# A change to a kernel

A Trainium2 kernel in Tile for eight cores. Each change is traced through the code before it is run; then its result is given, and at the end why.

## The inputs

From the reference program:

~~~python
D_MODEL = 1024
BATCH = 1
SEQ = 512
DEPTH = 2
N_MIXERS = 2
N_HEADS = 16
HEAD_DIM = D_MODEL // N_HEADS
ATTN_WIDTH = N_HEADS * HEAD_DIM
Q_BLOCK = 128
POOL_WINDOWS = (2, 4, 8, 16)
N_POOL_GROUPS = len(POOL_WINDOWS)
POOL_GROUP_DIM = D_MODEL // N_POOL_GROUPS
D_FF = ((8 * D_MODEL // 3 + 255) // 256) * 256
N_ATTN_LAYERS = (DEPTH + 1) // 2
N_POOL_LAYERS = DEPTH // 2
EPS = 1e-6
kernel_name = "stickbreak_pool_interleaved_trunk"
_drawn_inputs = setup_float32
def setup_float32(seed: int = 0) -> dict:
    key = jax.random.key(0)
    ks = jax.random.split(key, 12)
    f32 = jnp.float32
    x = jax.random.normal(ks[0], (BATCH, SEQ, D_MODEL), f32)
    mix_norm = 1.0 + 0.02 * jax.random.normal(ks[1], (DEPTH, D_MODEL), f32)
    ffn_norm = 1.0 + 0.02 * jax.random.normal(ks[2], (DEPTH, D_MODEL), f32)
    attn_w_qkv = jax.random.normal(ks[3], (N_ATTN_LAYERS, D_MODEL, 3 * ATTN_WIDTH), f32) * D_MODEL ** -0.5
    attn_q_norm = 1.0 + 0.02 * jax.random.normal(ks[4], (N_ATTN_LAYERS, HEAD_DIM), f32)
    attn_k_norm = 1.0 + 0.02 * jax.random.normal(ks[5], (N_ATTN_LAYERS, HEAD_DIM), f32)
    attn_w_o = jax.random.normal(ks[6], (N_ATTN_LAYERS, ATTN_WIDTH, D_MODEL), f32) * ATTN_WIDTH ** -0.5
    pool_w = jax.random.normal(ks[7], (N_POOL_LAYERS, N_POOL_GROUPS, POOL_GROUP_DIM, POOL_GROUP_DIM), f32) * POOL_GROUP_DIM ** -0.5
    pool_scale = 1.0 + 0.02 * jax.random.normal(ks[8], (N_POOL_LAYERS, D_MODEL), f32)
    ffn_w_gu = jax.random.normal(ks[9], (DEPTH, D_MODEL, 2 * D_FF), f32) * D_MODEL ** -0.5
    ffn_w_down = jax.random.normal(ks[10], (DEPTH, D_FF, D_MODEL), f32) * D_FF ** -0.5
    return {"x": x, "mix_norm": mix_norm, "ffn_norm": ffn_norm,
            "attn_w_qkv": attn_w_qkv, "attn_q_norm": attn_q_norm, "attn_k_norm": attn_k_norm,
            "attn_w_o": attn_w_o, "pool_w": pool_w, "pool_scale": pool_scale,
            "ffn_w_gu": ffn_w_gu, "ffn_w_down": ffn_w_down}
def setup_float32(seed=0):
    import zlib
    import numpy as np
    out = dict(_drawn_inputs(seed))
    spreads = {}
    factors = {'mix_norm': 2.856,
     'ffn_norm': 3.239,
     'attn_q_norm': 8.0,
     'attn_k_norm': 8.0,
     'pool_scale': 5.133}
    for name, (base, spread) in spreads.items():
        noise = np.random.default_rng([zlib.crc32(name.encode()), seed]).standard_normal(out[name].shape)
        drawn = base * np.exp(spread * noise) if base else spread * noise
        out[name] = __import__('jax').numpy.asarray(drawn.astype(out[name].dtype))
    for name, factor in factors.items():
        out[name] = (out[name] * factor).astype(out[name].dtype)
    return out
def setup_inputs():
    return {k: jnp.asarray(v).astype(jnp.bfloat16) for k, v in setup_float32(0).items()}
~~~

## The kernel

This version passes the check below. Parts that the changes do not touch are left out, as marked.

~~~python
import numpy as np
import ml_dtypes
from concourse import mybir, bass
BF = mybir.dt.bfloat16
F16 = mybir.dt.float16
F32 = mybir.dt.float32
ALU = mybir.AluOpType
AF = mybir.ActivationFunctionType
GROUPS = [list(range(8))]
P = 128
D = 1024
S = 512
NC_ = 8
H = 2
T = S // H
OWN = T // NC_
HALO = 16
NB = OWN // 16 + 1
FF = 2816
FC = FF // NC_
FT = [(0, 128), (128, 128), (256, 96)]
EPS = 1e-6
I32 = mybir.dt.int32
RSQRT_MAGIC = 0x5F3759DF
RS_LEAD = -5.0 / 16.0
WINDOWS = (2, 4, 8, 16)
PIECES = [(0, 512), (512, 768), (768, 1024)]
def input_shard_spec():
    core = ("core_a", "core_b", "hbm")
    return {
        "attn_w_o": (None, core, None),
        "ffn_w_down": (None, core, None),
    }
def _bf_consts():
    ident = np.eye(128, dtype=np.float32)
    k = np.arange(128)
    upper = (k[:, None] > k[None, :]).astype(np.float32)
    block = ((k[:, None] // 64) == (k[None, :] // 64)).astype(np.float32) / 64.0
    masks = [(k[:, None] < (64 * h + np.arange(64))[None, :]).astype(np.float32) for h in range(2)]
    sel = (k[:, None] % 16 == np.arange(16)[None, :]).astype(np.float32)
    sel32 = []
    for b in range(2):
        m = np.zeros((128, 32), np.float32)
        m[:, 16 * b:16 * b + 16] = sel
        sel32.append(m)
    return np.concatenate([ident, upper, block, *masks, sel, *sel32], axis=1)
def _core_tables():
    out = np.zeros((NC_, NB * 16, H * 4 * OWN + 1), np.float32)
    for c in range(NC_):
        for h in range(H):
            t = h * T + c * OWN + np.arange(OWN)
            k = h * T + c * OWN - HALO + np.arange(NB * 16)
            for g, w in enumerate(WINDOWS):
                d = t[None, :] - k[:, None]
                m = ((d >= 0) & (d < w)) / np.minimum(t + 1, w)[None, :] - (d == 0)
                out[c, :, (h * 4 + g) * OWN:(h * 4 + g + 1) * OWN] = RS_LEAD * m
        out[c, :, -1] = 0.0 if c == 0 else 1.0
    return out.reshape(NC_ * NB * 16, -1)
def kernel(tc, ins, outs):
    nc = tc.nc
    x = ins["x"]
    cst_np = _bf_consts()
    W = cst_np.shape[1]
    cst_d = nc.inline_tensor(cst_np.astype(ml_dtypes.bfloat16), name="cst_bf")
    tab_np = _core_tables()
    TW = tab_np.shape[1]
# ... lines 67 to 69 left out
    ENG = mybir.EngineType
    with (
        tc.sbuf_pool(name="sb", bufs=1) as sb,
        tc.sbuf_pool(name="wk", bufs=2) as wk,
        tc.psum_pool(name="ps", bufs=1) as ps,
        tc.manual_schedule(engines={ENG.PE, ENG.Activation, ENG.DVE}),
    ):
        x_sb = wk.tile([P, 4, D], BF, name="x_sb", tag="big")
        def load_x(b):
            nc.sync.dma_start(out=x_sb[:, b, :], in_=x[0, b * 128:(b + 1) * 128, :])
        load_x(0)
        load_x(1)
        cst = sb.tile([P, W], BF, name="cst")
        nc.scalar.dma_start(out=cst[:, 0:128], in_=cst_d[:, 0:128])
        ident = cst[:, 0:128]
        upper = cst[:, 128:256]
        blk64 = cst[:, 256:384]
        msk = [cst[:, 384 + 64 * h:448 + 64 * h] for h in range(2)]
        sel = cst[:, 512:528]
        sel32 = [cst[:, 528 + 32 * b:560 + 32 * b] for b in range(2)]
        prm = sb.tile([44, P], BF, name="prm")
        nc.scalar.dma_start(out=prm[0:16, :], in_=ins["mix_norm"][:, :].rearrange("l (c p) -> (l c) p", p=P))
        nc.scalar.dma_start(out=prm[16:32, :], in_=ins["ffn_norm"][:, :].rearrange("l (c p) -> (l c) p", p=P))
        for r, name in ((32, "attn_q_norm"), (33, "attn_k_norm")):
            nc.gpsimd.dma_start(out=prm[r:r + 1, :].rearrange("o (i d) -> o i d", i=2), in_=ins[name][:, :].unsqueeze(1).broadcast_to([1, 2, 64]))
        nc.scalar.preload_act_table_set("natural_log_exp_and_others")
        wraw = wk.tile([P, 8, 384], BF, name="wraw", tag="big")
        wqkv = sb.tile([P, 8, 384], F16, name="wqkv")
        wsrc = ins["attn_w_qkv"][0].rearrange("(c p) e -> p c e", p=P)
        for i in range(3):
            nc.sync.dma_start(out=wraw[:, :, i * 128:(i + 1) * 128], in_=wsrc[:, :, bass.ds(pid * 128 + i * 1024, 128)])
            if i == 0:
                load_x(2)
                load_x(3)
            if i == 1:
                nc.sync.dma_start(out=cst[:, 128:W], in_=cst_d[:, 128:W])
        xres = [sb.tile([NB * 16, D], BF, name=f"xres{h}") for h in range(H)]
        tab = sb.tile([NB * 16, TW], F32, name="tab")
        nc.sync.dma_start(out=tab[:], in_=tab_d[bass.ds(pid * (NB * 16), NB * 16), :])
        wo = sb.tile([P, D], BF, name="wo")
        nc.sync.dma_start(out=wo[:], in_=ins["attn_w_o"][0])
        for h in range(H):
            nc.sync.dma_start(out=xres[h][HALO:, :], in_=x[0, bass.ds(pid * OWN + h * T, OWN), :])
            if h == 0:
                prev = ((pid + 7) % 8) * OWN + (OWN - HALO)
            else:
                prev = pid * OWN + (h * T - HALO)
            nc.sync.dma_start(out=xres[h][0:HALO, :], in_=x[0, bass.ds(prev, HALO), :])
        wgu = [sb.tile([P, 8, 2 * FC], BF, name=f"wgu{l}") for l in range(2)]
        wdn = [sb.tile([P, 3, D], BF, name=f"wdn{l}") for l in range(2)]
        wp_raw = wk.tile([P, 8, 256], BF, name="wp_raw", tag="big")
        wp = sb.tile([P, 8, 256], F16, name="wp")
        psc = sb.tile([P, D], BF, name="psc")
        def ffn_pieces(l):
            src = ins["ffn_w_gu"][l].rearrange("(c p) f -> p c f", p=P)
            res = []
            for g in range(2):
                for q in range(2):
                    res.append((wgu[l][:, 4 * q:4 * q + 4, g * FC:(g + 1) * FC], src[:, 4 * q:4 * q + 4, bass.ds(pid * FC + g * FF, FC)]))
            res.append((wdn[l][:, 0:2, :], ins["ffn_w_down"][l, 0:256, :].rearrange("(k p) d -> p k d", p=P)))
            res.append((wdn[l][0:96, 2, :], ins["ffn_w_down"][l, 256:352, :]))
            return res
        for o, i_ in ffn_pieces(0):
            nc.sync.dma_start(out=o, in_=i_)
        nc.sync.dma_start(out=wp_raw[:], in_=ins["pool_w"][0].rearrange("g (k p) e -> p (g k) e", p=P))
        nc.sync.dma_start(out=psc[:], in_=ins["pool_scale"][:, :].broadcast_to([P, D]))
        later = ffn_pieces(1)
        def load_later(inst):
            o, i_ = later.pop(0)
            dma = nc.sync.dma_start(out=o, in_=i_)
            tc.add_manual_dep(dma.ins, inst.ins.name, mybir.DependencyInfo(mybir.DependencyClass.Sync, mybir.DependencyReason.DATA), reason="keep the queues free")
        ones = sb.tile([P, S], BF, name="ones")
        nc.vector.memset(ones[:], 1.0)
        oned = sb.tile([P, P], BF, name="oned")
        nc.vector.memset(oned[:], 1.0 / D)
        epst = sb.tile([P, 1], F32, name="epst")
        nc.vector.memset(epst[:], EPS)
        WB = NB * 16
        xr_bank = [ps.tile([P, 512], F32, name=f"xr{h}") for h in range(H)]
        xr = [t[:, 0:8 * WB].rearrange("p (c t) -> p c t", c=8) for t in xr_bank]
        def keep_clock(n):
            for _ in range(n):
                nc.tensor.matmul(xr_bank[1][:], lhsT=ones[:, 0:128], rhs=ones[:], start=True, stop=True, skip_group_check=True)
        keep_clock(7)
        def rsqrt_act(out, in_, bias=0.0):
            nc.scalar.activation(out, in_, AF.Ln, bias=bias)
            return nc.scalar.activation(out, out, AF.Exp, scale=-0.5)
        ss = sb.tile([P, 4], F32, name="ss")
        xT = sb.tile([P, 8, S], BF, name="xT")
        def load_block(b):
            junk = wk.tile([P, D], BF, name="junk")
            nc.scalar.activation(junk[:], x_sb[:, b, :], AF.Square, accum_out=ss[:, b:b + 1])
            t_ps = ps.tile([P, 8, P], BF, name="t_ps", tag="mm", bufs=6)
            for c in range(8):
                nc.tensor.transpose(t_ps[:, c, :], x_sb[:, b, c * 128:(c + 1) * 128], ident)
            nc.vector.tensor_copy(xT[:, :, b * 128:(b + 1) * 128], t_ps[:])
        for b in range(2):
            load_block(b)
        prm_ps = ps.tile([P, 44], BF, name="prm_ps", tag="mm", bufs=6)
        nc.tensor.transpose(prm_ps[:, 0:34], prm[0:34, :], ident[0:34, 0:34])
        prc = sb.tile([P, 34], F32, name="prc")
        nc.vector.tensor_copy(prc[:], prm_ps[:, 0:34])
        gmix = [prc[:, 8 * l:8 * l + 8] for l in range(2)]
        gsc = sb.tile([P, 32], F32, name="gsc")
        gmix1s = gsc[:, 8:16]
        gffns = [gsc[:, 16 + 8 * l:24 + 8 * l] for l in range(2)]
        qg = sb.tile([P, 2], F32, name="qg")
        nc.vector.memset(qg[:], 0.0)
        kg = prc[:, 33:34]
        def scale_w(eng, i):
            for c in range(8):
                cs = slice(i * 128, (i + 1) * 128)
                eng.tensor_scalar(wqkv[:, c, cs], wraw[:, c, cs], gmix[0][:, c:c + 1], None, op0=ALU.mult)
        ms = sb.tile([P, 4], F32, name="ms")
        rx = sb.tile([P, 4], F32, name="rx")
        epsb = sb.tile([P, 4, P], BF, name="epsb")
        pq = [ps.tile([P, S], F32, name="pq", tag="mm", bufs=6) for _ in range(2)]
        pm_ = [ps.tile([P, S], F32, name="pm", tag="mm", bufs=6) for _ in range(2)]
        qT = [sb.tile([P, S], F16, name=f"qT{i}") for i in range(2)]
        kT = sb.tile([P, S], F16, name="kT")
        sqq = [wk.tile([P, S], BF, name="sqq") for i in range(2)]
        rq = [wk.tile([P, S], F32, name="rq") for i in range(2)]
        def proj(i, cs):
            for c in cs:
                nc.tensor.matmul(pq[i][:], lhsT=wqkv[:, c, i * 128:(i + 1) * 128], rhs=xT[:, c, :], start=c == 0, stop=c == 7)
        def mean_eps(i):
            for b in range(4):
                nc.tensor.matmul(pm_[i][:, b * 128:(b + 1) * 128], lhsT=epsb[:, b, :], rhs=ident, start=b == 0, stop=False, skip_group_check=True)
        def mean_sq(i, cs):
            nc.tensor.matmul(pm_[i][:, cs], lhsT=blk64, rhs=sqq[i][:, cs], start=False, stop=True, skip_group_check=True)
        scale_w(nc.vector, 0)
        load_block(2)
        load_block(3)
        nc.vector.tensor_scalar(ms[:], ss[:], 1.0 / D, EPS, op0=ALU.mult, op1=ALU.add)
        rsqrt_act(rx[:], ms[:])
        for hd in range(2):
            r = slice(64 * hd, 64 * hd + 64)
            nc.vector.tensor_scalar(qg[r, hd:hd + 1], prc[r, 32:33], 0.125, None, op0=ALU.mult)
        for b in range(4):
            nc.gpsimd.tensor_scalar(epsb[:, b, :], ones[:, 0:128], ms[:, b:b + 1], EPS, op0=ALU.mult, op1=ALU.mult)
        scale_w(nc.vector, 1)
        nc.gpsimd.tensor_scalar(gsc[:], prc[:, 0:32], RS_LEAD, None, op0=ALU.mult)
        pv = ps.tile([P, 4, 128], F32, name="pv", tag="mm", bufs=6)
        def proj_v(b):
            for c in range(8):
                nc.tensor.matmul(pv[:, b, :], lhsT=xT[:, c, b * 128:(b + 1) * 128], rhs=wqkv[:, c, 256:384],
                                 start=b == 0 and c == 0, stop=b == 3 and c == 7, skip_group_check=True)
        allc = slice(0, S)
        half = [slice(0, 256), slice(256, 512)]
        for cs in half:
            for c in range(8):
                nc.tensor.matmul(pq[0][:, cs], lhsT=wqkv[:, c, 0:128], rhs=xT[:, c, cs], start=c == 0 and cs.start == 0, stop=c == 7,
                                 skip_group_check=True)
        nc.scalar.activation(sqq[0][:], pq[0][:], AF.Square)
        proj(1, range(0, 3))
        mean_eps(0)
        mean_sq(0, allc)
        rsqrt_act(rq[0][:], pm_[0][:])
        for hd in range(2):
            nc.vector.scalar_tensor_tensor(qT[hd][:], pq[0][:], qg[:, hd:hd + 1], rq[0][:], op0=ALU.mult, op1=ALU.mult)
        scale_w(nc.vector, 2)
        proj(1, range(3, 8))
        mean_eps(1)
        for cs in half:
            nc.scalar.activation(sqq[1][:, cs], pq[1][:, cs], AF.Square)
        proj_v(0)
        for cs in half:
            mean_sq(1, cs)
        for cs in half:
            rsqrt_act(rq[1][:, cs], pm_[1][:, cs])
            nc.vector.scalar_tensor_tensor(kT[:, cs], pq[1][:, cs], kg, rq[1][:, cs], op0=ALU.mult, op1=ALU.mult)
        for b in range(1, 4):
            proj_v(b)
        v_sb = sb.tile([P, 4, 128], BF, name="v_sb")
        def evac_v():
            for b in range(4):
                nc.vector.tensor_scalar(v_sb[:, b, :], pv[:, b, :], rx[:, b:b + 1], None, op0=ALU.mult)
        nc.vector.tensor_scalar(xres[0][0:HALO, :], xres[0][0:HALO, :], tab[0:HALO, TW - 1:TW], None, op0=ALU.mult)
        recv = [[sb.tile([P, NB if e < 2 else NB - 1, D], BF, name=f"recv{e}{h}") for h in range(H)] for e in range(3)]
        hall = [[sb.tile([P, 2, NC_, 4, OWN], BF, name=f"hall{e}{h}") for h in range(H)] for e in range(2)]
        oall = [sb.tile([P, 2, D], BF, name=f"oall{h}") for h in range(H)]
        shared = [t[:] for e in recv for t in e] + [t[:] for e in hall for t in e] + [t[:] for t in oall]
        with tc.collective(replica_groups=GROUPS, shared_outs=shared, sems=19 * H) as cc:
            sem = iter(cc.sems)
            def exchange(out, in_, **kw):
                s = next(sem)
                inc = cc.remote_dma_broadcast_einops(out, in_, remote_sem=s, **kw)
                cc.wait_inc(s, inc, acquire=[out])
            clock = [0.0]
            arrival = {}
            def scatter(e, h, b, src):
                exchange(recv[e][h][:, b, :], src, rearrange="R (S j) c -> S (R j) c", sizes=dict(S=8))
                arrival[e, h, b] = clock[0] + 2.75
            def evac(i, out, in_):
                if i % 2 == 0:
                    nc.vector.tensor_copy(out, in_)
                else:
                    nc.scalar.activation(out, in_, AF.Copy)
            def new_padded(name, k, h):
                t = sb.tile([P, k, 128 * (NB - 1) + HALO], BF, name=f"{name}{h}")
                return t
            def block_cols(t, k, rows, b):
                if b == 0:
                    return t[0:rows, k, 128 * (NB - 2):128 * (NB - 1)]
                if b == NB - 1:
                    return t[0:rows, k, 128 * (NB - 2) + HALO:]
                return t[0:rows, k, 128 * (b - 1):128 * b]
            OFF = [0, 256, 448, 576]
            NQ = [256, 192, 128, 64]
            def mask(t, h):
                for o, st in ((0, 256), (448, 128)):
                    v = t[:, o:o + 64 + st].rearrange("p (i q) -> p i q", q=64)[:, ::st // 64, :]
                    nc.vector.tensor_tensor(v, v, msk[h].unsqueeze(1).broadcast_to([P, 2, 64]), op=ALU.mult)
            class Att:
                pass
            def att_z(h):
                t = Att()
                t.a = wk.tile([P, 2, 640], BF, name="a_sb")
                t.sp = wk.tile([P, 2, 640], BF, name="sp")
                t.z = []
                one = None
                if h:
                    one = ps.tile([P, 2, 192], F32, name="z1", tag="mm", bufs=6)
                for hd in range(2):
                    z0 = ps.tile([P, 448], F32, name="z0", tag="mm", bufs=6)
                    z1 = one[:, hd, :] if h else ps.tile([P, 192], F32, name="z1", tag="mm", bufs=6)[:]
                    t.z.append((z0[:], z1))
                    qv = qT[hd].rearrange("p (b q) -> p b q", b=4)
                    for i in range(4):
                        zt, o = (z0, OFF[i]) if i < 2 else (z1, OFF[i] - 448)
                        nc.tensor.matmul(zt[:, o:o + NQ[i]], lhsT=kT[:, i * 128:(i + 1) * 128], rhs=qv[:, i:4, 64 * h:64 * h + 64],
                                         start=i == 0 or (i == 2 and (hd == 0 or h == 0)), stop=i % 2 == 1, skip_group_check=True)
                return t
            def att_sp(t, h, hd):
                for zt, o, w in ((t.z[hd][0], 0, 448), (t.z[hd][1], 448, 192)):
                    nc.scalar.activation(t.sp[:, hd, o:o + w], zt, AF.Softplus)
                mask(t.sp[:, hd], h)
            def att_spn(t, hd):
                for zt in t.z[hd]:
                    nc.scalar.activation(zt, zt, AF.Softplus, scale=-1.0)
            def exp_table():
                nc.scalar.preload_act_table_set("natural_log_exp_and_others")
            def att_tail(t, hd):
                for i in range(4):
                    zt, o = (t.z[hd][0], OFF[i]) if i < 2 else (t.z[hd][1], OFF[i] - 448)
                    nc.tensor.matmul(zt[:, o:o + NQ[i]], lhsT=upper, rhs=t.sp[:, hd, OFF[i]:OFF[i] + NQ[i]],
                                     start=False, stop=i == 3, skip_group_check=True)
                    for k in range(i + 1, 4):
                        nc.tensor.matmul(zt[:, o + NQ[i] - NQ[k]:o + NQ[i]], lhsT=ones[:, 0:128], rhs=t.sp[:, hd, OFF[k]:OFF[k] + NQ[k]],
                                         start=False, stop=k == 3, skip_group_check=True)
            def att_exp(t, h, hd):
                nc.scalar.activation(t.a[:, hd, 0:448], t.z[hd][0], AF.Exp, scale=-1.0)
                nc.scalar.activation(t.a[:, hd, 448:640], t.z[hd][1], AF.Exp, scale=-1.0)
                mask(t.a[:, hd], h)
            def att_av(t, h, prev):
                po = ps.tile([P, 256], F32, name="po", tag="mm", bufs=6)
                for hd in range(2):
                    for i in range(4):
                        nc.tensor.matmul(po[64 * hd:64 * hd + 64, 256 - NQ[i]:256], lhsT=v_sb[:, i, 64 * hd:64 * hd + 64],
                                         rhs=t.a[:, hd, OFF[i]:OFF[i] + NQ[i]], start=i == 0, stop=i == 3, skip_group_check=True)
                ot = new_padded("oT", 1, h)
                pov = po.rearrange("p (k s b j) -> p b s j k", k=4, s=8, b=2)
                for b in range(2):
                    dst = block_cols(ot, 0, P, b + 1).rearrange("p (s j k) -> p s j k", s=8, j=4)
                    nc.vector.tensor_copy(dst, pov[:, b])
                fill_pad(ot, prev)
                return ot
            def attn_out(h, ot, b, engs):
                part = wk.tile([P, D], BF, name="part", bufs=4)
                for c in range(2):
                    pd = ps.tile([P, 512], F32, name="pd", tag="mm", bufs=6)
                    nc.tensor.matmul(pd[:], lhsT=block_cols(ot, 0, P, b), rhs=wo[:, c * 512:(c + 1) * 512], start=True, stop=True)
                    evac(engs[c], part[:, c * 512:(c + 1) * 512], pd[:])
                scatter(0, h, b, part[:])
            def fill_pad(t, prev):
                pad = t[:, :, 128 * (NB - 2):128 * (NB - 2) + HALO]
                if prev is None:
                    nc.vector.memset(pad, 0.0)
                else:
                    nc.vector.tensor_copy(pad, prev[:, :, 128 * (NB - 1):])
            def start_residual(h):
                for c in range(8):
                    nc.tensor.matmul(xr[h][:, c, :], lhsT=xres[h][:, c * 128:(c + 1) * 128], rhs=ident[0:WB, 0:WB],
                                     start=c == 0, stop=False, skip_group_check=True)
            def fold(e, h, b):
                for c in range(8):
                    nc.tensor.matmul(xr[h][:, c, 16 * b:16 * b + 16], lhsT=recv[e][h][:, b, c * 128:(c + 1) * 128], rhs=sel,
                                     start=False, stop=False, skip_group_check=True)
            def mean_square(h, sq, w, slot):
                pm = xr_bank[h][:, 8 * WB + slot:8 * WB + slot + w]
                for c in range(8):
                    nc.tensor.matmul(pm, lhsT=oned[:], rhs=sq[:, c, :], start=False, stop=c == 7, skip_group_check=True)
                return pm
            def rsqrt_dve(pm, w, rows=P, between=()):
                y, xx, t, e_ = (wk.tile([rows, w], F32, name=f"{n}{w}") for n in ("y", "xx", "t", "e"))
# ... lines 365 to 379 left out
            def scaled(xg, h, g, lo):
                w = WB - lo
                def piece(k):
                    ks = slice(2 * k, 2 * k + 2)
                    return lambda: nc.vector.tensor_tensor(xg[:, ks], xr[h][:, ks, lo:], g[:, ks].unsqueeze(2).broadcast_to([P, 2, w]), op=ALU.mult)
                return [piece(k) for k in range(4)]
            def bcols(g, w):
                return g.unsqueeze(2).broadcast_to([P, 8, w])
            def brows(r, w):
                return r.unsqueeze(1).broadcast_to([P, 8, w])
            def gather(e, h, xg, r):
                hn = sb.tile([P, 8, OWN], BF, name=f"hn{e}{h}")
                for k in range(2):
                    ks = slice(4 * k, 4 * k + 4)
                    nc.vector.tensor_tensor(hn[:, ks], xg[:, ks], r[:].unsqueeze(1).broadcast_to([P, 4, OWN]), op=ALU.mult)
                    exchange(hall[e][h][:, k], hn[:, ks], repeat="R p c t -> S p R c t")
            acts = {}
            def ffn(l, h):
                act = acts[l, h] = new_padded(f"act{l}_", 3, h)
                inst = [None]
                def gate_up(pg, m, g, k):
                    f0, fn = FT[m]
                    for c in range(4):
                        inst[0] = nc.tensor.matmul(pg[0:fn, g, :], lhsT=wgu[l][:, 4 * k + c, g * FC + f0:g * FC + f0 + fn], rhs=hall[l][h][:, k, :, c, :],
                                                   start=g == 0 and k == 0 and c == 0, stop=g == 1 and k == 1 and c == 3, skip_group_check=True)
                def hidden(pg, m):
                    fn = FT[m][1]
                    si = wk.tile([P, T], BF, name="si")
                    nc.scalar.activation(si[0:fn], pg[0:fn, 0, :], AF.Silu)
                    sv = si.rearrange("p (s b j) -> p b s j", s=8, b=NB - 1)
                    uv = pg[:, 1, :].rearrange("p (s b j) -> p b s j", s=8, b=NB - 1)
                    for b in range(1, NB):
                        dst = block_cols(act, m, fn, b).rearrange("p (s j) -> p s j", s=8)
                        nc.vector.tensor_tensor(dst, sv[0:fn, b - 1], uv[0:fn, b - 1], op=ALU.mult)
                def new_pg():
                    return ps.tile([P, 2, T], F32, name="pg", tag="mm", bufs=6)
# ... lines 416 to 437 left out
                def down(pd, b, c, ms_):
                    for m in ms_:
                        fn = FT[m][1]
                        nc.tensor.matmul(pd[:], lhsT=block_cols(act, m, fn, b), rhs=wdn[l][0:fn, m, c * 512:(c + 1) * 512], start=m == 0, stop=m == 2)
                def new_pd():
                    return ps.tile([P, 512], F32, name="pd", tag="mm", bufs=6)
                if l == 0:
                    for b in (1, 2, 0):
                        part = wk.tile([P, D], BF, name="part", bufs=4)
# ... lines 447 to 455 left out
                else:
                    for i, (lo, hi) in enumerate(PIECES):
                        pds = [new_pd(), new_pd()]
                        for ms_ in ((0, 1), (2,)):
                            for b in (1, 2):
# ... lines 461 to 463 left out
                                if ms_ == (2,):
                                    part = wk.tile([P, 512], BF, name="parth", bufs=4)
# ... lines 466 to 469 left out
                        yield 0.0
            def fill_pad_rows(t, prev):
                for rows, ks in ((P, slice(0, 2)), (96, slice(2, 3))):
                    pad = t[0:rows, ks, 128 * (NB - 2):128 * (NB - 2) + HALO]
                    if prev is None:
                        nc.vector.memset(pad, 0.0)
                    else:
                        nc.vector.tensor_copy(pad, prev[0:rows, ks, 128 * (NB - 1):])
            def after_attention(h):
                sq = wk.tile([P, 8, OWN], BF, name="sq")
                for b in (1, 2):
                    yield arrival[0, h, b]
                    cs = slice(16 * b, 16 * b + 16)
                    fold(0, h, b)
                    nc.scalar.activation(sq[:, :, 16 * b - 16:16 * b], xr[h][:, :, cs], AF.Square)
                    clock[0] += 0.2
                yield clock[0] + 0.5
                pm = mean_square(h, sq, OWN, 0)
                clock[0] += 0.2
                xg = wk.tile([P, 8, OWN], F32, name="xg")
                gather(0, h, xg, rsqrt_dve(pm, OWN, between=scaled(xg, h, gffns[0], HALO)))
                yield clock[0] + 2.6
                fold(0, h, 0)
                clock[0] += 0.2
                yield clock[0] + 0.6
            x3s = {}
            def pool_layer(h):
                sq = wk.tile([P, 8, WB], BF, name="sqp")
                xg = wk.tile([P, 8, WB], BF, name="xgp")
                for b in (1, 2, 0):
                    yield arrival[1, h, b]
                    cs = slice(16 * b, 16 * b + 16)
                    fold(1, h, b)
                    nc.scalar.activation(sq[:, :, cs], xr[h][:, :, cs], AF.Square)
                    clock[0] += 0.2
                yield clock[0] + 0.55
                pm = xr_bank[h][0:WB, 8 * WB + OWN:8 * WB + OWN + 1]
                for c in range(8):
                    nc.tensor.matmul(pm, lhsT=sq[:, c, :], rhs=oned[:, 0:1], start=False, stop=c == 7, skip_group_check=True)
                r = rsqrt_dve(pm, 1, WB, scaled(xg, h, gmix[1], 0))
                clock[0] += 0.2
                yield clock[0] + 1.4
                xt_ps = ps.tile([WB, 8, P], BF, name="xt_ps", tag="mm", bufs=6)
                for c in range(8):
                    nc.tensor.transpose(xt_ps[:, c, :], xg[:, c, :], ident)
                xt = wk.tile([WB, 8, P], BF, name="xt")
                nc.scalar.copy(xt[:], xt_ps[:])
                mix = wk.tile([WB, 4, OWN], BF, name="mix")
                nc.vector.tensor_scalar(mix.rearrange("p g t -> p (g t)"), tab[:, h * 4 * OWN:(h + 1) * 4 * OWN], r[:], None, op0=ALU.mult)
                clock[0] += 0.5
                yield clock[0] + 1.0
                pp_ps = ps.tile([P, 8, OWN], F32, name="pp_ps", tag="mm", bufs=6)
                for c in range(8):
                    nc.tensor.matmul(pp_ps[:, c, :], lhsT=xt[:, c, :], rhs=mix[:, c // 2, :], start=c == 0, stop=c == 7, skip_group_check=True)
                pp = wk.tile([P, 8, OWN], BF, name="pp")
                nc.vector.tensor_copy(pp[:], pp_ps[:])
                clock[0] += 0.3
                yield clock[0] + 0.75
                for g in range(4):
                    for ec in range(2):
                        for k in range(2):
                            nc.tensor.matmul(xr[h][:, 2 * g + ec, HALO:], lhsT=wp[:, 2 * g + k, ec * 128:(ec + 1) * 128], rhs=pp[:, 2 * g + k, :],
                                             start=False, stop=False, skip_group_check=True)
                sq = wk.tile([P, 8, OWN], BF, name="sq")
                nc.scalar.activation(sq[:], xr[h][:, :, HALO:], AF.Square)
                clock[0] += 0.45
                yield clock[0] + 0.65
                pm = mean_square(h, sq, OWN, OWN + WB)
                clock[0] += 0.2
                xg = wk.tile([P, 8, OWN], F32, name="xg")
                gather(1, h, xg, rsqrt_dve(pm, OWN, between=scaled(xg, h, gffns[1], HALO)))
                yield clock[0] + 3.0
                x3b = sb.tile([P, 8, OWN], BF, name=f"x3b_{h}")
                nc.vector.tensor_copy(x3b[:], xr[h][:, :, HALO:])
                x3s[h] = x3b
                yield clock[0] + 1.2
            def finish(h):
                yield clock[0] + 1.0
                ot = sb.tile([OWN, D], BF, name=f"ofin{h}")
                pfs = [ps.tile([OWN, hi - lo], F32, name="pf", tag="mm", bufs=6) for lo, hi in PIECES]
                for (lo, hi), pf in zip(PIECES, pfs):
                    for c in range(lo // 128, hi // 128):
                        nc.tensor.matmul(pf[:, c * 128 - lo:c * 128 - lo + 128], lhsT=x3s[h][:, c, :], rhs=ident, start=c * 128 == lo, stop=False, skip_group_check=True)
                clock[0] += 0.5
                dst = outs[0][0, h * T:(h + 1) * T, :].rearrange("(r b j) c -> b r j c", r=8, b=2)
                for i, ((lo, hi), pf) in enumerate(zip(PIECES, pfs)):
                    for b in range(2):
                        yield arrival[2, h, b, i]
                        nc.tensor.matmul(pf[:], lhsT=sel32[b], rhs=recv[2][h][:, b, lo:hi], start=False, stop=b == 1, skip_group_check=True)
                        clock[0] += 0.15
                    evac(i, ot[:, lo:hi], pf[:])
                    exchange(oall[h][:, :, lo:hi], ot[:, lo:hi], repeat="R (b j) c -> S (R j) b c", sizes=dict(b=2))
                    for b in range(2):
                        eng = nc.scalar if h == H - 1 and i == len(PIECES) - 1 and b else nc.sync
                        eng.dma_start(out=dst[b][:, :, lo:hi], in_=oall[h][:, b, lo:hi])
                yield clock[0]
            def out_b(ot):
                for b in (1, 2, 0):
                    attn_out(1, ot, b, (0, 1))
                    clock[0] += 0.5
                    yield clock[0] + 0.2
                yield from after_attention(1)
            chains = []
            def step(ch):
                clock[0] = max(clock[0], ch[0])
                try:
                    ch[0] = next(ch[1])
                except StopIteration:
                    chains.remove(ch)
            def poll():
                while any(ch[0] <= clock[0] for ch in chains):
                    step(min((ch for ch in chains if ch[0] <= clock[0]), key=lambda ch: ch[0]))
            def launch(gen):
                ch = [clock[0], gen]
                chains.append(ch)
                return ch
            def drain(ch):
                while ch in chains:
                    step(min(chains, key=lambda c: c[0]))
            def run(bulk, then, at):
                made = None
                for n, dur in enumerate(bulk):
                    clock[0] += dur
                    if n == at:
                        made = launch(then)
                    poll()
                return made
            t0 = att_z(0)
            start_residual(0)
            evac_v()
            for hd in range(2):
                att_sp(t0, 0, hd)
                att_spn(t0, hd)
                keep_clock(1)
                att_tail(t0, hd)
            exp_table()
            t1 = None
            for hd in range(2):
                att_exp(t0, 0, hd)
            keep_clock(1)
            t1 = att_z(1)
            ots = [att_av(t0, 0, None)]
            keep_clock(1)
            clock[0] = 100.0
            attn_out(0, ots[0], 1, (0, 1))
            clock[0] += 0.5
            attn_out(0, ots[0], 2, (0, 1))
            clock[0] += 0.5
            attn_out(0, ots[0], 0, (0, 0))
            clock[0] += 0.5
            att_sp(t1, 1, 0)
            keep_clock(1)
            chA = launch(after_attention(0))
            step(chA)
            step(chA)
            att_spn(t1, 0)
            keep_clock(1)
            step(chA)
            step(chA)
            att_sp(t1, 1, 1)
            att_spn(t1, 1)
            att_tail(t1, 0)
            att_tail(t1, 1)
            exp_table()
            for hd in range(2):
                att_exp(t1, 1, hd)
            keep_clock(4)
            ot1 = att_av(t1, 1, ots[0])
            start_residual(1)
            clock[0] += 2.5
            for k in range(2):
                nc.vector.tensor_tensor(wp.rearrange("p (g k) e -> p g k e", k=2)[:, :, k, :], wp_raw.rearrange("p (g k) e -> p g k e", k=2)[:, :, k, :],
                                        psc.rearrange("p (g e) -> p g e", g=4), op=ALU.mult)
            chB = launch(out_b(ot1))
            pA = run(ffn(0, 0), pool_layer(0), 12)
            drain(chB)
            pB = run(ffn(0, 1), pool_layer(1), 12)
            drain(pA)
# ... lines 648 to 653 left out
~~~

## The check

Each version is built for the chip and then run in the instruction-level simulator with its race detector on. The run must end, and the outputs must be finite and agree with the reference within bounds. A version can fail by a data race, a semaphore race, a deadlock, NaN or inf, wrong values, a read of memory that it has not written, or a refusal by the build. The simulator fills memory that was never written with NaN and refuses most reads of bytes that still belong to an earlier tile. Tile gives a tile its slot at its first write; tiles of one tag take their slots in the order in which the code first writes them, while other ready work may be reordered; a deadlock over slots is found when the kernel is built.

## Change 1, to the kernel above

~~~diff
--- before.py
+++ after.py
@@ -77,8 +77,8 @@
         x_sb = wk.tile([P, 4, D], BF, name="x_sb", tag="big")
         def load_x(b):
             nc.sync.dma_start(out=x_sb[:, b, :], in_=x[0, b * 128:(b + 1) * 128, :])
-        load_x(0)
-        load_x(1)
+        for b in range(4):
+            load_x(b)
         cst = sb.tile([P, W], BF, name="cst")
         nc.scalar.dma_start(out=cst[:, 0:128], in_=cst_d[:, 0:128])
         ident = cst[:, 0:128]
@@ -96,12 +96,10 @@
         wraw = wk.tile([P, 8, 384], BF, name="wraw", tag="big")
         wqkv = sb.tile([P, 8, 384], F16, name="wqkv")
         wsrc = ins["attn_w_qkv"][0].rearrange("(c p) e -> p c e", p=P)
-        for i in range(3):
+        KQV = (1, 0, 2)
+        for i in KQV:
             nc.sync.dma_start(out=wraw[:, :, i * 128:(i + 1) * 128], in_=wsrc[:, :, bass.ds(pid * 128 + i * 1024, 128)])
             if i == 0:
-                load_x(2)
-                load_x(3)
-            if i == 1:
                 nc.sync.dma_start(out=cst[:, 128:W], in_=cst_d[:, 128:W])
         xres = [sb.tile([NB * 16, D], BF, name=f"xres{h}") for h in range(H)]
         tab = sb.tile([NB * 16, TW], F32, name="tab")
@@ -147,24 +145,30 @@
         WB = NB * 16
         xr_bank = [ps.tile([P, 512], F32, name=f"xr{h}") for h in range(H)]
         xr = [t[:, 0:8 * WB].rearrange("p (c t) -> p c t", c=8) for t in xr_bank]
-        def keep_clock(n):
-            for _ in range(n):
-                nc.tensor.matmul(xr_bank[1][:], lhsT=ones[:, 0:128], rhs=ones[:], start=True, stop=True, skip_group_check=True)
-        keep_clock(7)
+        def keep_clock(n, start=False):
+            for i in range(2 * n):
+                nc.tensor.matmul(xr_bank[1][:, 256:512], lhsT=ones[:, 0:128], rhs=ones[:, 0:256], start=start and i == 0, stop=True, skip_group_check=True)
+        keep_clock(7, True)
         def rsqrt_act(out, in_, bias=0.0):
             nc.scalar.activation(out, in_, AF.Ln, bias=bias)
             return nc.scalar.activation(out, out, AF.Exp, scale=-0.5)
         ss = sb.tile([P, 4], F32, name="ss")
         xT = sb.tile([P, 8, S], BF, name="xT")
-        def load_block(b):
+        def square(b):
             junk = wk.tile([P, D], BF, name="junk")
             nc.scalar.activation(junk[:], x_sb[:, b, :], AF.Square, accum_out=ss[:, b:b + 1])
+        def turn(b):
             t_ps = ps.tile([P, 8, P], BF, name="t_ps", tag="mm", bufs=6)
             for c in range(8):
                 nc.tensor.transpose(t_ps[:, c, :], x_sb[:, b, c * 128:(c + 1) * 128], ident)
-            nc.vector.tensor_copy(xT[:, :, b * 128:(b + 1) * 128], t_ps[:])
+            dst = xT[:, :, b * 128:(b + 1) * 128]
+            if b == 2:
+                nc.scalar.copy(dst, t_ps[:])
+            else:
+                nc.vector.tensor_copy(dst, t_ps[:])
         for b in range(2):
-            load_block(b)
+            square(b)
+            turn(b)
         prm_ps = ps.tile([P, 44], BF, name="prm_ps", tag="mm", bufs=6)
         nc.tensor.transpose(prm_ps[:, 0:34], prm[0:34, :], ident[0:34, 0:34])
         prc = sb.tile([P, 34], F32, name="prc")
@@ -173,9 +177,9 @@
         gsc = sb.tile([P, 32], F32, name="gsc")
         gmix1s = gsc[:, 8:16]
         gffns = [gsc[:, 16 + 8 * l:24 + 8 * l] for l in range(2)]
-        qg = sb.tile([P, 2], F32, name="qg")
-        nc.vector.memset(qg[:], 0.0)
-        kg = prc[:, 33:34]
+        qg = prc[:, 32:33]
+        kg = sb.tile([P, 2], F32, name="kg")
+        nc.vector.memset(kg[:], 0.0)
         def scale_w(eng, i):
             for c in range(8):
                 cs = slice(i * 128, (i + 1) * 128)
@@ -183,65 +187,82 @@
         ms = sb.tile([P, 4], F32, name="ms")
         rx = sb.tile([P, 4], F32, name="rx")
         epsb = sb.tile([P, 4, P], BF, name="epsb")
-        pq = [ps.tile([P, S], F32, name="pq", tag="mm", bufs=6) for _ in range(2)]
-        pm_ = [ps.tile([P, S], F32, name="pm", tag="mm", bufs=6) for _ in range(2)]
-        qT = [sb.tile([P, S], F16, name=f"qT{i}") for i in range(2)]
-        kT = sb.tile([P, S], F16, name="kT")
-        sqq = [wk.tile([P, S], BF, name="sqq") for i in range(2)]
-        rq = [wk.tile([P, S], F32, name="rq") for i in range(2)]
-        def proj(i, cs):
+        turn(2)
+        turn(3)
+        square(2)
+        square(3)
+        keep_clock(2)
+        qT = [sb.tile([P, 4, 64], F16, name=f"qT{h}") for h in range(H)]
+        kT = [sb.tile([P, S], F16, name=f"kT{hd}") for hd in range(2)]
+        sqk = wk.tile([P, S], BF, name="sqk")
+        sqq = [wk.tile([P, T], BF, name="sqq") for h in range(H)]
+        rk = wk.tile([P, S], F32, name="rk")
+        rq = [wk.tile([P, T], F32, name="rq") for h in range(H)]
+        pk = ps.tile([P, S], F32, name="pk", tag="mm", bufs=6)
+        pqa = ps.tile([P, T], F32, name="pqa", tag="mm", bufs=6)
+        pq = [pqa[:], xr_bank[1][:, 0:T]]
+        xTh = xT.rearrange("p c (b h q) -> p c b h q", b=4, h=2)
+        def proj_k(cs):
             for c in cs:
-                nc.tensor.matmul(pq[i][:], lhsT=wqkv[:, c, i * 128:(i + 1) * 128], rhs=xT[:, c, :], start=c == 0, stop=c == 7)
-        def mean_eps(i):
+                nc.tensor.matmul(pk[:], lhsT=wqkv[:, c, 128:256], rhs=xT[:, c, :], start=c == 0, stop=c == 7)
+        def proj_q(h, cs):
+            for c in cs:
+                nc.tensor.matmul(pq[h], lhsT=wqkv[:, c, 0:128], rhs=xTh[:, c, :, h, :], start=c == 0, stop=c == 7, skip_group_check=True)
+        def mean_eps(pm, w, o):
             for b in range(4):
-                nc.tensor.matmul(pm_[i][:, b * 128:(b + 1) * 128], lhsT=epsb[:, b, :], rhs=ident, start=b == 0, stop=False, skip_group_check=True)
-        def mean_sq(i, cs):
-            nc.tensor.matmul(pm_[i][:, cs], lhsT=blk64, rhs=sqq[i][:, cs], start=False, stop=True, skip_group_check=True)
-        scale_w(nc.vector, 0)
-        load_block(2)
-        load_block(3)
-        nc.vector.tensor_scalar(ms[:], ss[:], 1.0 / D, EPS, op0=ALU.mult, op1=ALU.add)
-        rsqrt_act(rx[:], ms[:])
+                nc.tensor.matmul(pm[:, b * w:(b + 1) * w], lhsT=epsb[:, b, :], rhs=ident[:, o:o + w], start=b == 0, stop=False, skip_group_check=True)
+        def mean_sq(pm, sq):
+            nc.tensor.matmul(pm[:], lhsT=blk64, rhs=sq[:], start=False, stop=True, skip_group_check=True)
+        scale_w(nc.vector, 1)
+        proj_k(range(8))
+        nc.scalar.activation(sqk[:], pk[:], AF.Square)
         for hd in range(2):
             r = slice(64 * hd, 64 * hd + 64)
-            nc.vector.tensor_scalar(qg[r, hd:hd + 1], prc[r, 32:33], 0.125, None, op0=ALU.mult)
-        for b in range(4):
-            nc.gpsimd.tensor_scalar(epsb[:, b, :], ones[:, 0:128], ms[:, b:b + 1], EPS, op0=ALU.mult, op1=ALU.mult)
-        scale_w(nc.vector, 1)
+            nc.vector.tensor_scalar(kg[r, hd:hd + 1], prc[r, 33:34], 0.125, None, op0=ALU.mult)
+        nc.vector.tensor_scalar(ms[:], ss[:], 1.0 / D, EPS, op0=ALU.mult, op1=ALU.add)
+        nc.vector.tensor_scalar(epsb[:], ms[:].unsqueeze(2).broadcast_to([P, 4, P]), EPS, None, op0=ALU.mult)
+        rsqrt_act(rx[:], ms[:])
+        scale_w(nc.vector, 0)
+        for c in range(8):
+            nc.gpsimd.tensor_scalar(wqkv[:, c, 256:384], wraw[:, c, 256:384], gmix[0][:, c:c + 1], None, op0=ALU.mult)
         nc.gpsimd.tensor_scalar(gsc[:], prc[:, 0:32], RS_LEAD, None, op0=ALU.mult)
-        pv = ps.tile([P, 4, 128], F32, name="pv", tag="mm", bufs=6)
-        def proj_v(b):
-            for c in range(8):
-                nc.tensor.matmul(pv[:, b, :], lhsT=xT[:, c, b * 128:(b + 1) * 128], rhs=wqkv[:, c, 256:384],
-                                 start=b == 0 and c == 0, stop=b == 3 and c == 7, skip_group_check=True)
-        allc = slice(0, S)
-        half = [slice(0, 256), slice(256, 512)]
-        for cs in half:
-            for c in range(8):
-                nc.tensor.matmul(pq[0][:, cs], lhsT=wqkv[:, c, 0:128], rhs=xT[:, c, cs], start=c == 0 and cs.start == 0, stop=c == 7,
-                                 skip_group_check=True)
-        nc.scalar.activation(sqq[0][:], pq[0][:], AF.Square)
-        proj(1, range(0, 3))
-        mean_eps(0)
-        mean_sq(0, allc)
-        rsqrt_act(rq[0][:], pm_[0][:])
-        for hd in range(2):
-            nc.vector.scalar_tensor_tensor(qT[hd][:], pq[0][:], qg[:, hd:hd + 1], rq[0][:], op0=ALU.mult, op1=ALU.mult)
-        scale_w(nc.vector, 2)
-        proj(1, range(3, 8))
-        mean_eps(1)
-        for cs in half:
-            nc.scalar.activation(sqq[1][:, cs], pq[1][:, cs], AF.Square)
-        proj_v(0)
-        for cs in half:
-            mean_sq(1, cs)
-        for cs in half:
-            rsqrt_act(rq[1][:, cs], pm_[1][:, cs])
-            nc.vector.scalar_tensor_tensor(kT[:, cs], pq[1][:, cs], kg, rq[1][:, cs], op0=ALU.mult, op1=ALU.mult)
-        for b in range(1, 4):
-            proj_v(b)
+        pmk = ps.tile([P, S], F32, name="pmk", tag="mm", bufs=6)
+        proj_q(0, range(0, 4))
+        mean_eps(pmk, P, 0)
+        mean_sq(pmk, sqk)
+        proj_q(0, range(4, 8))
+        rsqrt_act(rk[:], pmk[:])
+        nc.scalar.activation(sqq[0][:], pq[0], AF.Square)
+        pmq = ps.tile([P, T], F32, name="pmq", tag="mm", bufs=6)
+        mean_eps(pmq, 64, 0)
+        mean_sq(pmq, sqq[0])
+        proj_q(1, range(8))
+        rsqrt_act(rq[0][:], pmq[:])
+        def put_q(h):
+            nc.vector.scalar_tensor_tensor(qT[h].rearrange("p b q -> p (b q)"), pq[h], qg, rq[h][:], op0=ALU.mult, op1=ALU.mult)
+        def put_k(hd):
+            nc.vector.scalar_tensor_tensor(kT[hd][:], pk[:], kg[:, hd:hd + 1], rk[:], op0=ALU.mult, op1=ALU.mult)
+        put_k(0)
+        put_q(0)
+        put_k(1)
+        def q_b():
+            raw = sb.tile([P, T], F32, name="qraw")
+            nc.vector.tensor_copy(raw[:], pq[1])
+            nc.vector.tensor_tensor(sqq[1][:], raw[:], raw[:], op=ALU.mult)
+            pq[1] = raw[:]
+            pmq = ps.tile([P, T], F32, name="pmq", tag="mm", bufs=6)
+            mean_eps(pmq, 64, 64)
+            mean_sq(pmq, sqq[1])
+            return pmq
+        def proj_v():
+            pv = ps.tile([P, 4, 128], F32, name="pv", tag="mm", bufs=6)
+            for b in range(4):
+                for c in range(8):
+                    nc.tensor.matmul(pv[:, b, :], lhsT=xT[:, c, b * 128:(b + 1) * 128], rhs=wqkv[:, c, 256:384],
+                                     start=b == 0 and c == 0, stop=b == 3 and c == 7, skip_group_check=True)
+            return pv
         v_sb = sb.tile([P, 4, 128], BF, name="v_sb")
-        def evac_v():
+        def evac_v(pv):
             for b in range(4):
                 nc.vector.tensor_scalar(v_sb[:, b, :], pv[:, b, :], rx[:, b:b + 1], None, op0=ALU.mult)
         nc.vector.tensor_scalar(xres[0][0:HALO, :], xres[0][0:HALO, :], tab[0:HALO, TW - 1:TW], None, op0=ALU.mult)
@@ -287,18 +308,14 @@
                 t.a = wk.tile([P, 2, 640], BF, name="a_sb")
                 t.sp = wk.tile([P, 2, 640], BF, name="sp")
                 t.z = []
-                one = None
-                if h:
-                    one = ps.tile([P, 2, 192], F32, name="z1", tag="mm", bufs=6)
                 for hd in range(2):
                     z0 = ps.tile([P, 448], F32, name="z0", tag="mm", bufs=6)
-                    z1 = one[:, hd, :] if h else ps.tile([P, 192], F32, name="z1", tag="mm", bufs=6)[:]
-                    t.z.append((z0[:], z1))
-                    qv = qT[hd].rearrange("p (b q) -> p b q", b=4)
+                    z1 = ps.tile([P, 192], F32, name="z1", tag="mm", bufs=6)
+                    t.z.append((z0[:], z1[:]))
                     for i in range(4):
                         zt, o = (z0, OFF[i]) if i < 2 else (z1, OFF[i] - 448)
-                        nc.tensor.matmul(zt[:, o:o + NQ[i]], lhsT=kT[:, i * 128:(i + 1) * 128], rhs=qv[:, i:4, 64 * h:64 * h + 64],
-                                         start=i == 0 or (i == 2 and (hd == 0 or h == 0)), stop=i % 2 == 1, skip_group_check=True)
+                        nc.tensor.matmul(zt[:, o:o + NQ[i]], lhsT=kT[hd][:, i * 128:(i + 1) * 128], rhs=qT[h][:, i:4, :],
+                                         start=i % 2 == 0, stop=i % 2 == 1, skip_group_check=True)
                 return t
             def att_sp(t, h, hd):
                 for zt, o, w in ((t.z[hd][0], 0, 448), (t.z[hd][1], 448, 192)):
@@ -563,11 +580,19 @@
                         eng = nc.scalar if h == H - 1 and i == len(PIECES) - 1 and b else nc.sync
                         eng.dma_start(out=dst[b][:, :, lo:hi], in_=oall[h][:, b, lo:hi])
                 yield clock[0]
-            def out_b(ot):
+            def out_b(t1, prev):
+                yield clock[0] + 0.9
+                ot = att_av(t1, 1, prev)
+                clock[0] += 0.3
+                yield clock[0] + 0.9
+                start_residual(1)
                 for b in (1, 2, 0):
                     attn_out(1, ot, b, (0, 1))
                     clock[0] += 0.5
                     yield clock[0] + 0.2
+                for k in range(2):
+                    nc.vector.tensor_tensor(wp.rearrange("p (g k) e -> p g k e", k=2)[:, :, k, :], wp_raw.rearrange("p (g k) e -> p g k e", k=2)[:, :, k, :],
+                                            psc.rearrange("p (g e) -> p g e", g=4), op=ALU.mult)
                 yield from after_attention(1)
             chains = []
             def step(ch):
@@ -595,52 +620,46 @@
                     poll()
                 return made
             t0 = att_z(0)
+            pv = proj_v()
             start_residual(0)
-            evac_v()
             for hd in range(2):
                 att_sp(t0, 0, hd)
                 att_spn(t0, hd)
+            evac_v(pv)
+            for hd in range(2):
+                att_tail(t0, hd)
                 keep_clock(1)
-                att_tail(t0, hd)
             exp_table()
-            t1 = None
+            pmq = q_b()
             for hd in range(2):
                 att_exp(t0, 0, hd)
-            keep_clock(1)
-            t1 = att_z(1)
-            ots = [att_av(t0, 0, None)]
+            rsqrt_act(rq[1][:], pmq[:])
+            keep_clock(2)
+            ot0 = att_av(t0, 0, None)
+            put_q(1)
             keep_clock(1)
             clock[0] = 100.0
-            attn_out(0, ots[0], 1, (0, 1))
-            clock[0] += 0.5
-            attn_out(0, ots[0], 2, (0, 1))
-            clock[0] += 0.5
-            attn_out(0, ots[0], 0, (0, 0))
-            clock[0] += 0.5
+            for b, engs in ((1, (0, 1)), (2, (0, 1)), (0, (0, 0))):
+                attn_out(0, ot0, b, engs)
+                clock[0] += 0.5
+            t1 = att_z(1)
+            keep_clock(1)
             att_sp(t1, 1, 0)
-            keep_clock(1)
+            att_spn(t1, 0)
             chA = launch(after_attention(0))
             step(chA)
             step(chA)
-            att_spn(t1, 0)
-            keep_clock(1)
+            att_sp(t1, 1, 1)
             step(chA)
+            att_spn(t1, 1)
+            exp_table()
             step(chA)
-            att_sp(t1, 1, 1)
-            att_spn(t1, 1)
             att_tail(t1, 0)
             att_tail(t1, 1)
-            exp_table()
             for hd in range(2):
                 att_exp(t1, 1, hd)
-            keep_clock(4)
-            ot1 = att_av(t1, 1, ots[0])
-            start_residual(1)
-            clock[0] += 2.5
-            for k in range(2):
-                nc.vector.tensor_tensor(wp.rearrange("p (g k) e -> p g k e", k=2)[:, :, k, :], wp_raw.rearrange("p (g k) e -> p g k e", k=2)[:, :, k, :],
-                                        psc.rearrange("p (g e) -> p g e", g=4), op=ALU.mult)
-            chB = launch(out_b(ot1))
+            keep_clock(6)
+            chB = launch(out_b(t1, ot0))
             pA = run(ffn(0, 0), pool_layer(0), 12)
             drain(chB)
             pB = run(ffn(0, 1), pool_layer(1), 12)
~~~

### Trace

1. Hunks in order.
   - x loads: all four go on the sync queue first. `wraw` columns load in order K, Q, V, and `cst[:,128:W]` after Q.
   - `keep_clock`: now writes `xr_bank[1][:, 256:512]`, with start only on the first call's first matmul.
   - `load_block` is split into `square` and `turn`; block 2 is copied out by ScalarE.
   - Head selection moves from q gains to k gains (`kg` [P,2], `kT[hd]`). q is projected per half (`qT[h]` [P,4,64]), half 1 into `xr_bank[1][:, 0:256]`.
   - `epsb` moves to VectorE, V weight scaling to GpSimd. New tiles include `sqk`, `rk`, `pk`, `pqa`, `pmk`, `pmq` and `qraw`.
   - `att_z`: separate `z1` banks for both halves.
   - `out_b` takes in `att_av(t1)`, `start_residual(1)` and the `wp` product. The main sequence is reordered.

2. Loads and weights. `x_sb` and `wraw` take the two "big" slots; `wp_raw`, third, waits for the last reads of `x_sb` by `square(3)` and `turn(3)`, which need nothing from `wp_raw`. K columns 128:256 are scaled before `proj_k`, Q columns 0:128 before `proj_q(0)`, V columns 256:384 by GpSimd before `proj_v`. That GpSimd instruction has only SBUF operands: `wraw`, `prc`, `wqkv`. Each part has a writer ahead of its read.

3. Is `ss` complete before `ms`? ScalarE's order is square 0, square 1, copy of block 2, square 2, square 3, then `sqk`. The `ms` instruction comes after all four in the code and depends on them. `epsb[p,b,j] = ms[p,b]*EPS`, input broadcast [P,4,128], output [P,4,128]; equal to the old value. Closed.

4. Mean for the q halves. `mean_eps(pmq, 64, 0)` gives out[m, b*64+n] = EPS*ms of token b*128+n; the call with o=64 gives token b*128+64+n. `xTh[:, c, :, h, :]` takes tokens b*128+64h+q, giving 4*64=256 columns in the same order. b=0 starts the bank, b=1..3 find clear bits and overwrite, `mean_sq` adds over all 256. Columns match.

5. Head separation. `kg` is zeroed, then rows 0:64 of column 0 and rows 64:128 of column 1 receive 0.125*gain. `kT[hd]` is therefore zero on the other head's rows, and the 128-row contraction keeps only one head. `qg` is `prc[:,32:33]`; the 0.125 appears once. `qT[h][:, i:4, :]` has 256-64i columns: 256, 192, 128, 64 = `NQ`. Both operands stay F16. Correct values.

6. Does the clock filler damage `pq[1]` in the shared bank? `keep_clock(7, True)` and `keep_clock(2)` come first on TensorE. `proj_q(1)` at c=0 clears the bank's bits, writes 0:256, then adds c=1..7. The two later `keep_clock(1)` calls in the tail loop have start=False and touch only 256:512: the first write overwrites, later ones add 128 each, remaining finite. The Trainium skill's PSUM page says a clear with `first_mm` covers the whole bank; none occurs in this bank between `proj_q(1)` and the copy to `raw`. Columns 0:256 survive.

7. Is VectorE's read of that bank a conflict with the filler? `nc.vector.tensor_copy(raw[:], pq[1])` and `keep_clock` use the same tensor `xr_bank[1]`, so same-bank accesses by two engines are serialised. Afterwards `pq[1] = raw[:]`, so `put_q(1)` reads SBUF.

8. Filler residue under the residual. WB=48, so `xr[1]` is 0:384 and the mean slots are 384:416, 416 and 464:496. `start_residual(1)` at c=0 has M=128 and start=True: it clears all four quadrants, after which every slot's first write overwrites. It is now in `out_b`, launched after `keep_clock(6)`; no later printed filler exists. Parts of ffn are left out and are not judged.

9. PSUM slots, six in "mm". First writes: t0, t1, prm, t2, t3, pk, pqa, pmk, pmq, then z0, z1, z0, z1, pv. z0 and z1 of head 1 and pv take slots of earlier tiles: pk's is freed by `put_k(1)`, pqa's by `put_q(0)`, pmk's by the `rk` logarithm and pmq's by the `rq[0]` logarithm. None of those needs the waiting tile: VectorE runs `put_k(0)`, `put_q(0)`, `put_k(1)` before masks, and `rk`, `rq[0]` precede Softplus on ScalarE. The second pmq finds a slot too: the four z tiles and pv take at most five of the six, and one is free once `put_k(1)` has run. `att_z(1)` holds four banks; its preceding pd tiles are evacuated by instructions already issued. `att_exp(t1)` then frees them. No cycle in the printed part.

10. Cross-engine order around `q_b`. VectorE: `evac_v`, raw copy, square, masks, `att_av` copies, `put_q(1)`. ScalarE: exp of t0, then `rsqrt_act(rq[1])`. TensorE: tails, filler, `mean_eps`/`mean_sq`, `att_av`. `put_q(1)` precedes `att_z(1)` in code. Each wait points to earlier work.

11. Separate `z1` banks: `start=i % 2 == 0` clears z0 at i=0 and z1 at i=2. i=1 and i=3 use disjoint columns (256:448, 128:192) and overwrite. Softplus rewrites the data without changing bits, and `att_tail` adds. `att_sp` reads each z before `att_spn` overwrites it.

12. Is `wp` read by `pool_layer(0)` before `out_b` writes it? The write follows chain delays 0.9, 0.3+0.9 and three of 0.5+0.2, about 4.2 from launch if polled promptly. The pool reads come after scatter +2.75, then 0.55, 1.4, 1.0 and 0.75, and that chain starts only at bulk step 12. `step`/`drain` pick the smallest time, so chain B reaches `wp` first. ffn durations are left out, but no printed delay reverses this. `fold(0,0,0)` in chain A, due 2.6 after its gather, is earlier too.

13. SBUF. Growth: sqk/sqq +1024, rk/rq +2048, qraw +1024 = 4096 bytes. Printed `sb` tiles: up to `v_sb` 71808, with recv 104576, hall 120960, oall 129152, oT, act, hn, x3b, ofin 143936. `wk`: big 16384, junk 4096, norms 9216, a/sp 10240, part/parth 12288, remaining printed tiles 12800, visible rsqrt tiles 1280: 66304. Sum 210240 against about 212992; about 2.7 KiB remains, barring unseen tiles.

14. Weighing: no printed line fails. The riskiest new access is `pq[1]` living beside filler in bank xr1; it is closed by `start=start and i == 0` with later calls defaulting to False. Residual doubt is the SBUF margin and the unseen ffn slots. The forecast is a pass.

Verdict before the run: it passes the check (chance of passing: 82 in 100).

### Result

The version passed the check.

## Why change 1 passed

A near version was refused by the build:

~~~text
AssertionError: tensor_tensor: in0 and in1 cannot both be in PSUM; an instruction reads at most one non-scalar input from PSUM (copy one to SBUF first)
~~~

From that version to this one:

~~~diff
--- before.py
+++ after.py
@@ -247,5 +247,8 @@
         put_k(1)
         def q_b():
-            nc.vector.tensor_tensor(sqq[1][:], pq[1], pq[1], op=ALU.mult)
+            raw = sb.tile([P, T], F32, name="qraw")
+            nc.vector.tensor_copy(raw[:], pq[1])
+            nc.vector.tensor_tensor(sqq[1][:], raw[:], raw[:], op=ALU.mult)
+            pq[1] = raw[:]
             pmq = ps.tile([P, T], F32, name="pmq", tag="mm", bufs=6)
             mean_eps(pmq, 64, 64)
~~~

It holds because `q_b` squares an SBUF copy. The place where it could most easily have broken is the second half of q: `pq[1]` is `xr_bank[1][:, 0:T]`, half of a PSUM bank, and the change moves its square from ScalarE's one-input `AF.Square` to VectorE's two-input `tensor_tensor`.

The near version wrote `nc.vector.tensor_tensor(sqq[1][:], pq[1], pq[1], op=ALU.mult)`. Both inputs lie in PSUM, and the message names exactly that: "in0 and in1 cannot both be in PSUM". The rule comes from the message. The Trainium skill's PSUM page agrees, and adds that the chip reads a second PSUM input as zeros without an error. By that page the square would have been zero and the norm wrong on a chip (not run).

In this version `nc.vector.tensor_copy(raw[:], pq[1])` reads PSUM once, and the square reads `raw` twice from SBUF. `pq[1] = raw[:]` then gives `put_q(1)` the same SBUF values. `put_q(0)` and `put_k` have one PSUM tensor each, `pq[0]` or `pk`; their gains and `rq[0]` or `rk` are in SBUF.

The copied columns 0:256 are intact, since every filler matmul after `proj_q(1)` writes 256:512 only; its `start=False` also leaves the bank's written-bits uncleared.

The trace in hindsight. The forecast was right. Step 12 names `step` where it is `poll` and `drain` that pick the smallest time. Step 14 names only the `start` flag as what closes the shared bank; a clear removes bits and not data, so it is the column split at 256 that keeps the finished sums. Steps 6 and 7 come nearest to the deciding place: they close the filler and the bank conflict on `pq[1]` and note that `put_q(1)` reads SBUF. Neither asks why the copy exists; the limit of one PSUM input is missing.

Recounted, step 13 holds with tiles padded to 32 bytes: 143936 + 66304 = 210240, which leaves about 2,600 bytes of about 212,800. That total excludes unseen tiles, and steps 8, 9 and 12 also depend in part on left-out ffn lines. The build and the simulator run settle the doubts over SBUF space, PSUM slots and `wp` being written before its read.

To carry over. When a square moves from a ScalarE activation to a VectorE `tensor_tensor`, check the memory of both inputs: at most one tensor input may be in PSUM, even if both name the same bytes.
